# A change to a kernel

A Trainium2 kernel in Tile for eight cores. Each change is traced through the code before it is run; then its result is given, and at the end why.

## The inputs

From the reference program:

~~~python
D_MODEL = 1024
BATCH = 1
SEQ = 256
DEPTH = 2
MEM_LEN = 256
MLA_HEADS = 8
MLA_NOPE = 64
MLA_ROPE = 32
MLA_V = 64
MLA_Q_RANK = 384
MLA_KV_RANK = 256
ROPE_BASE = 10000.0
NSA_HEADS = 8
NSA_KV_HEADS = 2
NSA_GROUP = NSA_HEADS // NSA_KV_HEADS
NSA_DH = 64
CMP_STRIDE = 16
CMP_BLOCK = 2 * CMP_STRIDE
CMP_HIDDEN = 128
SEL_BLOCK = 64
N_SEL = 16
WINDOW = 512
FORCED_SCORE = 1e4
XA_HEADS = 4
XA_DH = D_MODEL // XA_HEADS
D_FF = 2816
CONV_W = 3
QB = 128
DEEPNORM_ALPHA = (2.0 * DEPTH) ** 0.25
DEEPNORM_BETA = (8.0 * DEPTH) ** -0.25
LN_EPS = 1e-5
RMS_EPS = 1e-6
NEG = -1e30
IN_SPLITS = (
    MLA_Q_RANK,
    MLA_KV_RANK,
    MLA_ROPE,
    NSA_HEADS * NSA_DH,
    NSA_KV_HEADS * NSA_DH,
    NSA_KV_HEADS * NSA_DH,
    NSA_KV_HEADS * NSA_DH,
    NSA_KV_HEADS * NSA_DH,
    NSA_KV_HEADS * NSA_DH,
    NSA_KV_HEADS * NSA_DH,
    NSA_HEADS * 3,
)
IN_COLS = sum(IN_SPLITS)
MIX_WIDTH = MLA_HEADS * MLA_V + NSA_HEADS * NSA_DH
~~~

The reference program's inputs, by name, type and shape, before any split over the cores:

~~~text
x: bfloat16 [1, 256, 1024]
mem: bfloat16 [1, 256, 1024]
ln_in_g: bfloat16 [1024]
ln_in_b: bfloat16 [1024]
ln_mem_g: bfloat16 [1024]
ln_mem_b: bfloat16 [1024]
w_in: bfloat16 [2, 1024, 1976]
mla_cq_g: bfloat16 [2, 384]
mla_w_uq: bfloat16 [2, 384, 768]
mla_ckv_g: bfloat16 [2, 256]
mla_w_ukv: bfloat16 [2, 256, 1024]
nsa_pe_k: bfloat16 [2, 32, 64]
nsa_w1_k: bfloat16 [2, 2048, 128]
nsa_b1_k: bfloat16 [2, 128]
nsa_w2_k: bfloat16 [2, 128, 64]
nsa_pe_v: bfloat16 [2, 32, 64]
nsa_w1_v: bfloat16 [2, 2048, 128]
nsa_b1_v: bfloat16 [2, 128]
nsa_w2_v: bfloat16 [2, 128, 64]
w_out: bfloat16 [2, 1024, 1024]
ln1_g: bfloat16 [2, 1024]
ln1_b: bfloat16 [2, 1024]
xa_wq: bfloat16 [2, 1024, 1024]
xa_wkv: bfloat16 [2, 1024, 2048]
xa_wo: bfloat16 [2, 1024, 1024]
ln2_g: bfloat16 [2, 1024]
ln2_b: bfloat16 [2, 1024]
ffn_w_up: bfloat16 [2, 1024, 5632]
ffn_conv_w: bfloat16 [2, 3, 5632]
ffn_conv_b: bfloat16 [2, 5632]
ffn_w_down: bfloat16 [2, 2816, 1024]
ln3_g: bfloat16 [2, 1024]
ln3_b: bfloat16 [2, 1024]
~~~

## The kernel

This version passes the check below. Parts that the changes do not touch are left out, as marked.

~~~python
import numpy as np
import ml_dtypes
from concourse import mybir
import concourse.bass as bass
AF = mybir.ActivationFunctionType
ALU = mybir.AluOpType
AX = mybir.AxisListType
BF = mybir.dt.bfloat16
FH = mybir.dt.float16
F32 = mybir.dt.float32
RG = [list(range(8))]
DEPTH = 3
S = 256
D = 1024
L = 2
ALPHA = (2.0 * L) ** 0.25
LN_EPS = 1e-5
RMS_EPS = 1e-6
NEG = -1e30
FLOOR = -1e29
MLA_SCALE = 96.0 ** -0.5
NSA_SCALE = 64.0 ** -0.5
NC_CMP = 15
C_ID, C_MK = 0, 128
C_END = 256
H_ID, H_ON, H_O1 = 0, 128, 256
H_O5 = 384
H_END = 512
P_B0, P_B1, P_CB = 0, 128, 384
P_END = 416
# ... lines 31 to 67 left out
def input_shard_spec():
    a8 = ("core_a", "core_b", "hbm")
    a4 = ("core_a", "core_b")
    return {
        "x": (None, a8, None),
        "mem": (None, "hbm", None),
        "mla_w_uq": (None, None, a8),
        "mla_w_ukv": (None, None, a8),
        "xa_wo": (None, a4, None),
        "ffn_w_down": (None, a8, None),
    }
def kernel(tc, ins, outs):
# ... lines 80 to 91 left out
    with ExitStack() as es:
        wp = es.enter_context(tc.sbuf_pool(name="wp", bufs=1))
# ... lines 94 to 96 left out
        s1 = es.enter_context(tc.sbuf_pool(name="s1", bufs=1))
        pp = es.enter_context(tc.psum_pool(name="pp", bufs=7))
        pj = es.enter_context(tc.psum_pool(name="pj", bufs=1))
        def ps(shape, dt=F32):
            return pp.tile(shape, dt, tag="ps", name="ps")
        mm = nc.tensor.matmul
        xin = wp.tile([32, D], BF, name="xin")
        nc.scalar.dma_start(out=xin[:], in_=ins["x"][0])
        cst = wp.tile([128, C_END], BF, name="cst")
        nc.sync.dma_start(out=cst[:], in_=ctab[:, :])
        hst = wp.tile([128, H_END], FH, name="hst")
        nc.scalar.dma_start(out=hst[:], in_=htab[:, :])
        memin = wp.tile([128, D], BF, name="memin")
        rowsL = wp.tile([16, 128], BF, name="rowsL")
        rowsM = wp.tile([16, 128], BF, name="rowsM")
        for i, n in enumerate(["ln_in_g", "ln_in_b", "ln_mem_g", "ln_mem_b"]):
            if i == 2:
                nc.scalar.dma_start(out=memin[:], in_=ins["mem"][0])
            nc.scalar.dma_start(out=(rowsL, rowsM)[i // 2][8 * (i % 2):8 * (i % 2) + 8, :],
                                in_=ins[n].rearrange("(c p) -> c p", p=128))
        rowsA = wp.tile([96, 128], BF, name="rowsA")
        rowsC = wp.tile([16, 352], BF, name="rowsC")
        rowsG = wp.tile([14, 128], BF, name="rowsG")
        rowsP = wp.tile([64, 128], BF, name="rowsP")
        kro = wp.tile([128, 64], F32, name="kro")
        per = wp.tile([128, P_END], BF, name="per")
        qtb = wp.tile([128, S], F32, name="qtb")
        W = [dict() for _ in range(L)]
        queue = []
        DI = mybir.DependencyInfo(mybir.DependencyClass.Sync, mybir.DependencyReason.DATA)
        gate_on = []
        mk = {}
        def last_trigger():
            return next(i for i in reversed(nc.cur_bb.bb.instructions)
                        if i.engine == mybir.EngineType.Pool and "Trigger" in type(i).__name__)
        def ld(dst, src):
            i = nc.sync.dma_start(out=dst, in_=src)
            while gate_on:
                tc.add_manual_dep(i.ins, gate_on.pop().name, DI)
            dep = 5 if len(queue) < 24 else DEPTH
            if len(queue) >= dep:
                tc.add_manual_dep(i.ins, queue[-dep].ins.name, DI)
            queue.append(i)
        def ls(dst, src):
            nc.sync.dma_start(out=dst, in_=src)
        def load_lat(l):
            w = W[l]
            win = ins["w_in"][l].rearrange("(k p) n -> p k n", p=128)
            w["lat"] = wp.tile([128, 8, 768], BF, name="w_lat")
            for k in range(0, 8, 2):
                ld(w["lat"][:, k:k + 2, 0:672], win[:, k:k + 2, 0:672])
        def load_attn(l, part=None):
            w = W[l]
            if part != 1:
                load_nsa_a(l)
            if part != 0:
                load_nsa_b(l)
        def load_nsa_a(l):
            w = W[l]
            win = ins["w_in"][l].rearrange("(k p) n -> p k n", p=128)
            w["nsa"] = wp.tile([128, 8, 451], BF, name="w_nsa")
            n = w["nsa"]
            ld(n[:, :, 0:64], win[:, :, bass.ds(pid * 64 + 672, 64)])
            ld(n[:, :, 192:256], win[:, :, bass.ds(g64 + 1440, 64)])
            ld(n[:, :, 256:320], win[:, :, bass.ds(g64 + 1696, 64)])
            if l == 0:
                ld(per[:], ptab[bass.ds(pid, 1)].rearrange("o p f -> p (o f)"))
            ld(n[:, :, 64:128], win[:, :, bass.ds(g64 + 1184, 64)])
            ld(n[:, :, 128:192], win[:, :, bass.ds(g64 + 1312, 64)])
        def load_nsa_b(l):
            w = W[l]
            win = ins["w_in"][l].rearrange("(k p) n -> p k n", p=128)
            n = w["nsa"]
            ld(n[:, :, 320:384], win[:, :, bass.ds(g64 + 1568, 64)])
            ld(n[:, :, 384:448], win[:, :, bass.ds(g64 + 1824, 64)])
            with nc.allow_non_contiguous_dma(reason="gates"):
                ld(n[:, :, 448:451], win[:, :, bass.ds(pid * 3 + 1952, 3)])
            w["uq"] = wp.tile([128, 3, 128], BF, name="w_uq")
            ld(w["uq"][:, :, 0:96], ins["mla_w_uq"][l].rearrange("(k p) n -> p k n", p=128))
            w["ukv"] = wp.tile([128, 2, 128], BF, name="w_ukv")
            ld(w["ukv"][:], ins["mla_w_ukv"][l].rearrange("(k p) n -> p k n", p=128))
            if l == 0:
                for i, n_ in enumerate(["nsa_pe_k", "nsa_pe_v"]):
                    ls(rowsP[32 * i:32 * i + 32, :], ins[n_].rearrange("l (j s) d -> (l j) (s d)", s=2))
                ld(qtb[:], qtab[:, :])
        def load_w1(l, part=None):
            w = W[l]
            if part == 1:
                for i, t in enumerate("kv"):
                    w1 = ins["nsa_w1_" + t][l].rearrange("(j p) n -> p j n", p=128)
                    for q in ((8,), (0, 8))[i]:
                        ld(w["w1"][:, i, q:q + 8], w1[:, q:q + 8])
                return
            w["w1"] = wp.tile([128, 2, 16, 128], BF, name="w_w1")
            w["w2"] = wp.tile([128, 2, 64], BF, name="w_w2")
            for i, t in enumerate("kv"):
                w1 = ins["nsa_w1_" + t][l].rearrange("(j p) n -> p j n", p=128)
                for q in range(0, 16, 8):
                    if part is None or (i == 0 and q == 0):
                        ld(w["w1"][:, i, q:q + 8], w1[:, q:q + 8])
                ls(w["w2"][:, i], ins["nsa_w2_" + t][l])
        def load_wout(l):
            w = W[l]
            w["out"] = wp.tile([128, 8, D], BF, name="w_out")
            wo = ins["w_out"][l]
            for half in range(2):
                v = wo[512 * half:512 * half + 512].rearrange("(h p) n -> p h n", p=64)
                for h in range(0, 8, 4):
                    ld(w["out"][64 * half:64 * half + 64, h:h + 4], v[:, h:h + 4])
        def load_xkv(l):
            w = W[l]
            w["wk"] = wp.tile([128, 8, 256], BF, name="w_xk")
            w["wv"] = wp.tile([128, 8, 256], BF, name="w_xv")
            kv = ins["xa_wkv"][l].rearrange("(k p) n -> p k n", p=128)
            ld(w["wk"][:], kv[:, :, bass.ds(hx256, 256)])
            ld(w["wv"][:], kv[:, :, bass.ds(hx256 + 1024, 256)])
        def load_xo(l):
            w = W[l]
            w["wo"] = wp.tile([128, 2, D], BF, name="w_xo")
            ld(w["wo"][:], ins["xa_wo"][l].rearrange("(k p) n -> p k n", p=128))
        def load_xq(l):
            w = W[l]
            w["wq"] = wp.tile([128, 8, D], BF, name="w_xq")
            v = ins["xa_wq"][l].rearrange("(k p) n -> p k n", p=128)
            for c in range(0, D, 256):
                ld(w["wq"][:, :, c:c + 256], v[:, :, c:c + 256])
        def load_up(l):
            w = W[l]
            w["up"] = wp.tile([128, 8, 704], BF, name="w_up")
            up = ins["ffn_w_up"][l].rearrange("(k p) n -> p k n", p=128)
            for half in range(2):
                for k in range(0, 8, 4):
                    ld(w["up"][:, k:k + 4, 352 * half:352 * half + 352],
                       up[:, k:k + 4, bass.ds(pid * 352 + 2816 * half, 352)])
        def load_dn(l):
            w = W[l]
            w["dn"] = wp.tile([128, 3, D], BF, name="w_dn")
            dn = ins["ffn_w_down"][l]
            ld(w["dn"][:, 0:2, :], dn[0:256].rearrange("(k p) n -> p k n", p=128))
            ld(w["dn"][0:96, 2, :], dn[256:352])
        load_lat(0)
        ls(kro[:], ktab[bass.ds(pid, 1)].rearrange("o p f -> p (o f)"))
        ls(rowsG[0:6, :], ins["mla_cq_g"].rearrange("l (c p) -> (l c) p", p=128))
        ls(rowsG[6:10, :], ins["mla_ckv_g"].rearrange("l (c p) -> (l c) p", p=128))
        ls(rowsG[10:12, :], ins["nsa_b1_k"][:, :])
        ls(rowsG[12:14, :], ins["nsa_b1_v"][:, :])
        load_attn(0)
        load_w1(0, 0)
        epsT = wp.tile([128, 2], F32, name="epsT")
        lg = wp.tile([128, 6, 32], F32, name="lg")
        peT = wp.tile([128, 64], BF, name="peT")
        ident = cst[:, C_ID:C_ID + 128]
        mask = cst[:, C_MK:C_MK + 128]
        identh = hst[:, H_ID:H_ID + 128]
        onesD = hst[:, H_ON:H_ON + 128]
        ones1 = hst[:, H_O1:H_O1 + 128]
        ones5 = hst[:, H_O5:H_O5 + 128]
        V, A, T = nc.vector, nc.scalar, nc.tensor
        PROD = ((0, 0), (0, 1), (1, 0))
        def lnexp():
            tc.keep_in_program_order(A.preload_act_table_set("natural_log_exp_and_others"))
        def bc(ap, n):
            return ap.unsqueeze(2).to_broadcast([ap.shape[0], ap.shape[1], n])
        def col(rows, P, nm, w_=128, off=0):
            p = ps([w_, P], BF)
            T.transpose(p[:], rows[0:P, off:off + w_], ident[0:P, 0:P])
            c = wp.tile([128, P], F32, name=nm)
            V.tensor_copy(c[0:w_, :], p[:])
            return c
        def allgather(dst, src, stream=None):
            with tc.collective(replica_groups=RG, shared_outs=[dst], sems=1, stream=stream) as cc:
                inc = cc.remote_dma_broadcast_einops(dst, src, remote_sem=cc.sems[0], repeat="R p f -> S p R f")
                cc.wait_inc(cc.sems[0], inc, acquire=[dst])
        def alltoall(dst, src, stream=None):
            with tc.collective(replica_groups=RG, shared_outs=[dst], sems=1, stream=stream) as cc:
                inc = cc.remote_dma_broadcast_einops(dst, src, remote_sem=cc.sems[0], rearrange="R p S f -> S p R f")
                cc.wait_inc(cc.sems[0], inc, acquire=[dst])
        def prep_attn(l):
            w = W[l]
            la = w["lat"]
            V.tensor_copy(la[:, :, 672:704], la[:, :, 640:672])
            for o in (704, 736):
                V.tensor_copy(la[:, :, o:o + 16], la[:, :, 656:672])
                V.tensor_copy(la[:, :, o + 16:o + 32], la[:, :, 640:656])
        def prep_uq(l):
            w = W[l]
            V.tensor_copy(w["uq"][:, :, 96:112], w["uq"][:, :, 80:96])
            V.tensor_copy(w["uq"][:, :, 112:128], w["uq"][:, :, 64:80])
        def hb_mm(l):
            w = W[l]
            w["hbp"] = hb = ps([128, 2])
            for i in range(2):
                for j in range(16):
                    mm(hb[:, i:i + 1], w["w1"][:, i, j, :], peT[:, 32 * i + 16 * l + j:32 * i + 16 * l + j + 1],
                       start=(j == 0), stop=(j == 15))
        def hb_add(l):
            w = W[l]
            w["hb"] = w2.tile([128, 2], F32, name="hb")
            V.tensor_tensor(w["hb"][:, 0:1], w["hbp"][:, 0:1], colG[:, 10 + l:11 + l], op=ALU.add)
            V.tensor_tensor(w["hb"][:, 1:2], w["hbp"][:, 1:2], colG[:, 12 + l:13 + l], op=ALU.add)
        def ln_stats(y, st, ys, lo, hi):
            r = slice(lo, hi)
            A.activation(ys[:, r, 1, :], y[:, r], AF.Square, scale=0.25)
            V.tensor_copy(ys[:, r, 0, :], y[:, r])
            for c in range(lo, hi):
                mm(st[:].rearrange("p a b -> p (a b)"), onesD, ys[:, c].rearrange("p a b -> p (a b)"),
                   start=(c == 0), stop=(c == 7))
        def ln_tail(y, st, g, b_, final=False, mid=None, in_psum=False):
            m2 = sb.tile([128, 32], F32, name="lnm2")
            A.activation(m2[:], st[:, 0, :], AF.Square)
            var = sb.tile([128, 32], F32, name="lnvar")
            V.scalar_tensor_tensor(var[:], st[:, 1, :], 16.0, m2[:], op0=ALU.mult, op1=ALU.subtract)
            yc = sb.tile([128, 8, 32], F32, name="lnyc")
            mu = st[:, 0:1, :]
            if in_psum:
                mus = sb.tile([128, 1, 32], F32, name="lnmu")
# ... lines 313 to 315 left out
            rs = sb.tile([128, 1, 32], F32, name="lnrs")
# ... lines 317 to 322 left out
            if final:
                xb = sb.tile([128, 8, 32], BF, name="xb")
# ... lines 325 to 328 left out
            hl = sb.tile([128, 2, 8, 32], FH, name="xhl")
            mk["hi"] = V.tensor_tensor(hl[:, 0], yc[:], bc(b_, 32), op=ALU.add).ins
            o = sb.tile([128, 8, 32], F32, name="lno")
# ... lines 332 to 335 left out
        def mem_norm():
            st = s1.tile([128, 2, 6], F32, name="stm")
            for i in range(2):
                V.bn_stats(out=st[:, i, :], in_=memin[:, 512 * i:512 * i + 512])
            mv = s1.tile([128, 2], F32, name="mvm")
            V.bn_aggr(out=mv[:], in_=st[:].rearrange("p a b -> p (a b)"))
            rs = s1.tile([128, 1], F32, name="rsm")
            A.activation(rs[:], mv[:, 1:2], AF.Ln, bias=epsT[:, 0:1], scale=1.0)
            A.activation(rs[:], rs[:], AF.Exp, scale=-0.5)
            mem["n"] = s1.tile([128, D], F32, name="fsend")
            V.tensor_scalar(mem["n"][:], memin[:], mv[:, 0:1], rs[:, 0:1], op0=ALU.subtract, op1=ALU.mult)
            mem["i"] = s1.tile([128, 128], F32, name="i32")
            V.tensor_copy(mem["i"][:], identh)
            mem["h"] = wp.tile([128, 8, 128], FH, name="memh")
            mem["l"] = wp.tile([128, 8, 128], FH, name="meml")
        def mem_T():
            mem["p"] = []
            for hh in range(2):
                pm = ps([128, 4, 128])
                for c in range(4):
                    cc_ = 4 * hh + c
                    T.transpose(pm[:, c, :], mem["n"][:, 128 * cc_:128 * cc_ + 128], mem["i"][:])
                mem["p"].append(pm)
        def mem_out():
            m32 = mem["m"]
            P = nc.gpsimd
            for hh in range(2):
                r = slice(4 * hh, 4 * hh + 4)
                P.tensor_tensor(m32[:, r], m32[:, r], bc(colM[:, r], 128), op=ALU.mult)
                P.tensor_tensor(m32[:, r], m32[:, r], bc(colM[:, 8 + 4 * hh:12 + 4 * hh], 128), op=ALU.add)
                P.tensor_copy(mem["h"][:, r], m32[:, r])
                P.tensor_tensor(mem["l"][:, r], m32[:, r], mem["h"][:, r], op=ALU.subtract)
        def xa_proj(l, key, p=None, ms=(0, 1)):
            w = W[l]
            if p is None:
                p = ps([128, 2, 128])
            for m in ms:
                for k in range(8):
                    for i, t in enumerate("hl"):
                        mm(p[:, m, :], w[key][:, k, 128 * m:128 * m + 128], mem[t][:, k, :],
                           start=(k == 0 and i == 0), stop=(k == 7 and i == 1))
            return p
        def xa_k_out(l, p):
            w = W[l]
            w["ks"] = s1.tile([128, 2, 2, 128], FH, name="ksend")
            A.activation(w["ks"][:, :, 0, :], p[:], AF.Copy, scale=1.0 / 16)
            V.scalar_tensor_tensor(w["ks"][:, :, 1, :], p[:], 1.0 / 16, w["ks"][:, :, 0, :],
                                   op0=ALU.mult, op1=ALU.subtract)
        def xa_v_out(l, p):
            W[l]["vT"] = s1.tile([128, 2, 128], FH, name="xvT")
            A.copy(W[l]["vT"][:], p[:])
        def xa_b(l):
            w = W[l]
            res = []
            for hh in range(2):
                p = ps([128, 512])
                for m in range(2):
                    mm(p[:], w["vT"][:, m, :], w["wo"][:, m, 512 * hh:512 * hh + 512], start=(m == 0), stop=(m == 1))
                res.append(p)
            return res
        def xa_b_out(l, res):
            w = W[l]
            w["bs"] = s1.tile([128, D], FH, name="bsend")
            A.copy(w["bs"][:, 0:512], res[0][:])
            A.copy(w["bs"][:, 512:1024], res[1][:])
        def gather_k(l):
            w = W[l]
            w["K"] = wp.tile([128, 8, 512], FH, name="K_all")
            allgather(w["K"][:], w["ks"][:].rearrange("p m a t -> p (m a t)"), stream="xa")
        def gather_b(l):
            w = W[l]
            w["B"] = [wp.tile([128, 8, 512], FH, name="B_all%d" % q) for q in range(2)]
            for q in range(2):
                allgather(w["B"][q][:], w["bs"][:, 512 * q:512 * q + 512], stream="xb%d" % q)
        def sm_max(sc, scale):
            mx = s4.tile([128, 2], F32, name="smx")
            V.reduce_max(mx[:, 0:1], sc[:, 0:128], axis=AX.X)
            V.reduce_max(mx[:, 1:2], sc[:, 128:384], axis=AX.X)
            nm = s4.tile([128, 2], F32, name="snm")
            V.tensor_scalar(nm[:], mx[:], FLOOR, -scale, op0=ALU.max, op1=ALU.mult)
            return nm
        def sm_exp(sc, nm, scale):
            p = s4.tile([128, 384], FH, name="sp128")
            d = s4.tile([128, 2], F32, name="sd")
            A.activation(p[:, 0:128], sc[:, 0:128], AF.Exp, bias=nm[:, 0:1], scale=scale, accum_out=d[:, 0:1])
            A.activation(p[:, 128:384], sc[:, 128:384], AF.Exp, bias=nm[:, 1:2], scale=scale, accum_out=d[:, 1:2])
            return p, d
        def sm_norm(pd, gate=None):
            p, d = pd
            r = s4.tile([128, 2], F32, name="sr")
            if gate is not None:
                V.scalar_tensor_tensor(r[:], d[:], 1e-30, gate, op0=ALU.max, op1=ALU.mult)
            else:
                V.tensor_scalar(r[:], d[:], 1e-30, None, op0=ALU.max)
            V.reciprocal(r[:], r[:])
            pn = sb.tile([128, 384], FH, name="spn128")
            V.tensor_scalar(pn[:, 0:128], p[:, 0:128], r[:, 0:1], None, op0=ALU.mult)
            V.tensor_scalar(pn[:, 128:384], p[:, 128:384], r[:, 1:2], None, op0=ALU.mult)
            return pn
        def pT_mm(pn):
            t = ps([128, 384], FH)
            for i in range(3):
                T.transpose(t[:, 128 * i:128 * i + 128], pn[:, 128 * i:128 * i + 128], identh)
            return t
        def pT_out(t, i):
            s_ = s1.tile([128, 384], FH, name="pT%d" % i)
            if i <= 1:
                A.copy(s_[:], t[:])
            else:
                V.tensor_copy(s_[:], t[:])
            return s_
        colC = []
        def ccol(t, r, rows=128):
            return colC[t][0:rows, r:r + 1]
# ... lines 450 to 455 left out
        junk = pj.tile([128, 256], F32, name="junk")
        def fill(us):
            for _ in range(int(us / 0.107)):
                mm(junk[:], identh, hst[:, 0:256], start=True, stop=True)
        pt = ps([128, 8, 32], BF)
        for c in range(8):
            T.transpose(pt[:, c, :], xin[:, 128 * c:128 * c + 128], ident[0:32, 0:32])
        st = ps([128, 2, 32])
        ys = sb.tile([128, 8, 2, 32], FH, name="lnys")
# ... lines 465 to 471 left out
        for l in range(L):
            w = W[l]
            n = w["nsa"]
            xall = s1.tile([128, 8, 256], FH, name="xall")
            allgather(xall[:], xhl[:, 0].rearrange("p c t -> p (c t)"))
            if l == 1:
                gate_on.append(mk["hi"])
                load_w1(1, 1)
            xa4 = xall[:].rearrange("p r (c t) -> p r c t", t=32)
            def q_proj():
                p = ps([128, 256])
                for k in range(8):
                    for a in range(2):
                        mm(p[64 * a:64 * a + 64, :], n[:, k, 0:64], xa4[:, :, k, :], start=(k == 0), stop=(k == 7))
                return p
            def kk_proj():
                p = ps([128, 256])
                for k in range(8):
                    mm(p[:], n[:, k, 192:320], xa4[:, :, k, :], start=(k == 0), stop=(k == 7))
                return p
            lat = ps([128, 7, 2, 32])
            for m in range(7):
                o = (128 * m) if m < 5 else (576 if m == 5 else 640)
                for k in range(8):
                    mm(lat[:, m].rearrange("p a b -> p (a b)"), w["lat"][:, k, o:o + 128],
# ... lines 497 to 500 left out
            l32 = s1.tile([128, 7, 32], F32, name="l32")
            A.copy(l32[:], lat[:, :, 1, :])
            V.tensor_tensor(l32[:], lat[:, :, 0, :], l32[:], op=ALU.add)
            sql = sb.tile([128, 5, 32], FH, name="sql")
# ... lines 505 to 508 left out
            for c in range(5):
                mm(ss[:, 0 if c < 3 else 1, :], ones1 if c < 3 else ones5, sql[:, c, :], start=(c in (0, 3)), stop=(c in (2, 4)))
            rsl = sb.tile([128, 2, 32], F32, name="rsl")
            qk = s1.tile([128, 256], FH, name="qT")
            A.copy(qk[:], pq_[:])
            if l == 1:
                pkk = kk_proj()
            A.activation(rsl[:], ss[:], AF.Ln, bias=epsT[:, 1:2], scale=256.0 / 384)
            A.activation(rsl[:], rsl[:], AF.Exp, scale=-0.5)
            kk = s1.tile([128, 256], FH, name="kkT")
            A.copy(kk[:], pkk[:])
            kt = sb.tile([128, 2, 32], F32, name="krt")
            V.tensor_tensor(kt[64:128], l32[64:128, 5:7, :], kro[64:128].rearrange("p (a b) -> p a b", a=2),
                            op=ALU.mult)
            V.tensor_tensor(lg[64:128, 5, :], kt[64:128, 0, :], kt[64:128, 1, :], op=ALU.add)
            V.tensor_tensor(lg[:, 0:3, :], lg[:, 0:3, :], rsl[:, 0:1, :].to_broadcast([128, 3, 32]), op=ALU.mult)
            V.tensor_tensor(lg[:, 3:5, :], lg[:, 3:5, :], rsl[:, 1:2, :].to_broadcast([128, 2, 32]), op=ALU.mult)
            lsend = sb.tile([128, 6, 2, 32], FH, name="lsend")
            A.copy(lsend[:, :, 0, :], lg[:])
            mk["lo"] = V.tensor_tensor(lsend[:, :, 1, :], lg[:], lsend[:, :, 0, :], op=ALU.subtract).ins
            if l == 0:
                colM = col(rowsM, 16, "colM")
                mem_T()
                prep_uq(0)
                pp_ = ps([128, 64], BF)
                T.transpose(pp_[:], rowsP[:], ident[0:64, 0:64])
                A.copy(peT[:], pp_[:])
            lall = s1.tile([128, 8, 384], FH, name="lall")
            allgather(lall[:], lsend[:].rearrange("p c a t -> p (c a t)"), stream="lat")
            la4 = lall[:].rearrange("p r (c a t) -> p r c a t", t=32, a=2)
            if l == 0:
                gate_on.append(mk["lo"])
                load_w1(0, 1)
                for i, n_ in enumerate(["ln1_g", "ln1_b", "ln2_g", "ln2_b", "ln3_g", "ln3_b"]):
                    ls(rowsA[16 * i:16 * i + 16, :], ins[n_].rearrange("l (c p) -> (l c) p", p=128))
                load_xkv(0)
                load_xo(0)
                load_wout(0)
                for half in range(2):
                    ls(rowsC[6 * half:6 * half + 6, :],
                       ins["ffn_conv_w"][:, :, bass.ds(pid * 352 + 2816 * half, 352)].rearrange("l t f -> (l t) f"))
                    ls(rowsC[12 + 2 * half:14 + 2 * half, :],
                       ins["ffn_conv_b"][:, bass.ds(pid * 352 + 2816 * half, 352)])
            if l == 1:
                gate_on.append(mk["lo"])
                load_wout(1)
                load_xo(1)
                with tc.issue_after(last_trigger()):
                    gather_k(1)
            kev = s1.tile([128, 2, 8, 16], FH, name="kev")
            def kv_mm(i):
                p = ps([128, 256])
                for k in range(8):
                    for a in range(2):
                        mm(p[64 * a:64 * a + 64, :], n[:, k, 64 + 64 * i:128 + 64 * i], xa4[:, :, k, :],
                           start=(k == 0), stop=(k == 7))
                return p
            def kv_out(i, p):
                v = p[:].rearrange("p (n j s) -> p s j n", s=2, j=8)
                A.copy(kev[0:64, i], v[0:64, 0])
                V.tensor_copy(kev[64:128, i], v[64:128, 1])
            def gelu_a(hk):
                u = sb.tile([128, 2, 15], F32, name="gu")
                V.tensor_tensor(u[:], hk[:], bc(w["hb"][:], 15), op=ALU.add)
                u2 = sb.tile([128, 2, 15], F32, name="gu2")
                V.scalar_tensor_tensor(u2[:], u[:], 0.044715, u[:], op0=ALU.mult, op1=ALU.mult)
                V.scalar_tensor_tensor(u2[:], u2[:], 1.0, u[:], op0=ALU.add, op1=ALU.mult)
                V.tensor_scalar(u2[:], u2[:], -50.0, None, op0=ALU.max)
                th = sb.tile([128, 2, 15], F32, name="gth")
                return u, (th, u2)
            def gelu_e(u, t2):
                A.activation(t2[0][:], t2[1][:], AF.Exp, scale=-2.0 * float(np.sqrt(2.0 / np.pi)))
            def gelu_fin(u, th):
                V.tensor_scalar(th[:], th[:], 1.0, None, op0=ALU.add)
                gb = sb.tile([128, 2, 15], FH, name="ggb")
                V.reciprocal(th[:], th[:])
                V.tensor_tensor(gb[:], u[:], th[:], op=ALU.mult)
                return gb
            def cmp_kv(gb):
                pk = ps([64, 15])
                mm(pk[:], w["w2"][:, 0, :], gb[:, 0, :], start=True, stop=True)
                pv = ps([15, 64])
                mm(pv[:], gb[:, 1, :], w["w2"][:, 1, :], start=True, stop=True)
                kcT = sb.tile([64, 15], FH, name="kcT")
                A.copy(kcT[:], pk[:])
                vc = sb.tile([15, 64], FH, name="vc")
                V.tensor_copy(vc[:], pv[:])
                return kcT, vc
            def cmp_scores(kcT):
                sc = ps([128, 32])
                for i in range(2):
                    mm(sc[:, 16 * i:16 * i + 15], qk[0:64, 128 * i:128 * i + 128], kcT[:], start=True, stop=False)
                    mm(sc[:, 16 * i:16 * i + 15], ident, per[:, P_CB + 16 * i:P_CB + 16 * i + 15],
                       start=False, stop=True)
                return sc
            def cmp_max(sc):
                mx = s4.tile([128, 2], F32, name="smx")
                scv = sc[:].rearrange("p (i n) -> p i n", n=16)
                V.reduce_max(mx[:], scv[:, :, 0:15], axis=AX.X)
                nm = s4.tile([128, 2], F32, name="snm")
                V.tensor_scalar(nm[:], mx[:], FLOOR, -NSA_SCALE, op0=ALU.max, op1=ALU.mult)
                return nm
            def cmp_exp(sc):
                return cmp_ex(sc, cmp_max(sc))
            def cmp_ex(sc, nm):
                scv = sc[:].rearrange("p (i n) -> p i n", n=16)
                pcm = sb.tile([128, 2, 15], F32, name="pcm")
                d = s4.tile([128, 2], F32, name="sd")
                for i in range(2):
                    A.activation(pcm[:, i, :], scv[:, i, 0:15], AF.Exp, bias=nm[:, i:i + 1], scale=NSA_SCALE,
                                 accum_out=d[:, i:i + 1])
                return pcm, d
            def cmp_norm(pcm, d):
                r = s4.tile([128, 2, 1], F32, name="sr2c")
                V.scalar_tensor_tensor(r[:, :, 0], d[:], 1e-30, gate[:, :, 0], op0=ALU.max, op1=ALU.mult)
                V.reciprocal(r[:, :, 0], r[:, :, 0])
                pcn = sb.tile([128, 2, 15], FH, name="pcn")
                V.tensor_tensor(pcn[:], pcm[:], r[:].to_broadcast([128, 2, 15]), op=ALU.mult)
                return pcn
            def cmp_T(pcn):
                tcm = ps([15, 2, 128], FH)
                for i in range(2):
                    T.transpose(tcm[:, i, :], pcn[:, i, :], identh)
                pTc = s1.tile([15, 256], FH, name="pTc")
                A.copy(pTc[:], tcm[:].rearrange("p a b -> p (a b)"))
                return pTc
            def hk_mm(kev):
                hk = ps([128, 2, 15])
                for i in range(2):
                    for j in range(16):
                        rhs = kev[:, i, j, 0:15] if j < 8 else kev[:, i, j - 8, 1:16]
                        mm(hk[:, i, :], w["w1"][:, i, j, :], rhs, start=(j == 0), stop=(j == 15))
                return hk
            def pv_nsa(br, pT):
                vv = vn[:, :, 64 * br:64 * br + 64]
                mm(oN[64:128, :], vv[:, 0, :], pT[:, 0:256], start=(br == 0), stop=False)
                mm(oN[64:128, 128:256], vv[:, 1, :], pT[:, 256:384], start=False, stop=False)
            scs = []
            for br in range(2):
                sc = ps([128, 384])
                r0 = 64 * br
                mm(sc[:, 0:128], qk[r0:r0 + 64, 0:128], kk[r0:r0 + 64, 0:128], start=True, stop=False)
                mm(sc[:, 0:128], ident, per[:, P_B0:P_B0 + 128], start=False, stop=True)
                mm(sc[:, 128:384], qk[r0:r0 + 64, 128:256], kk[r0:r0 + 64, :], start=True, stop=False)
                mm(sc[:, 128:384], ident, per[:, P_B1:P_B1 + 256], start=False, stop=True)
                scs.append(sc)
            nmS = sm_max(scs[0], NSA_SCALE)
            pdS = sm_exp(scs[0], nmS, NSA_SCALE)
            nmW = sm_max(scs[1], NSA_SCALE)
            if l == 0:
                mem["m"] = s1.tile([128, 8, 128], F32, name="fall")
                V.tensor_copy(mem["m"][:, 4:8], mem["p"][1][:])
            pdW = sm_exp(scs[1], nmW, NSA_SCALE)
            if l == 0:
                A.copy(mem["m"][:, 0:4], mem["p"][0][:])
                mem_out()
            vn = s1.tile([128, 2, 128], FH, name="vn")
            gt = sb.tile([128, 2, 3], F32, name="gt")
            for i in range(2):
                p = ps([128, 131])
                for k in range(8):
                    for q in range(4):
                        mm(p[32 * q:32 * q + 32, :], xa4[:, 4 * i + q, k, :], n[:, k, 320:451],
                           start=(k == 0), stop=(k == 7))
                A.copy(vn[:, i, :], p[:, 0:128])
                V.tensor_scalar(gt[:, i, :], p[:, 128:131], -80.0, None, op0=ALU.max)
            gate = sb.tile([128, 2, 3], F32, name="gate")
# ... lines 676 to 678 left out
            pvc = kv_mm(1)
            pnS = sm_norm(pdS, gate[:, :, 1])
            kv_out(0, pkc)
            pnW = sm_norm(pdW, gate[:, :, 2])
            kv_out(1, pvc)
            if l == 1:
                hb_mm(1)
                hb_add(1)
                hk = hk_mm(kev)
                u, th = gelu_a(hk)
                gelu_e(u, th)
            km = [s1.tile([128, 256], FH, name="km%d" % a) for a in range(2)]
            for a in range(2):
# ... lines 692 to 707 left out
                            mm(pvm[32 * q:32 * q + 32, i, :], la4[:, 4 * i + q, 3 + c, a, :], w["ukv"][:, c, 64:128],
                               start=(c == 0 and a == 0), stop=(c == 1 and a == 1))
            q32 = s1.tile([128, 256], F32, name="q32")
            V.tensor_tensor(q32[:], pq[:], qtb[:], op=ALU.mult)
            qm = [s1.tile([128, 256], FH, name="qm%d" % a) for a in range(2)]
            A.copy(qm[0][:], q32[:])
            A.copy(km[0][0:64, :], pk[:])
            V.tensor_tensor(qm[1][:], q32[:], qm[0][:], op=ALU.subtract)
            V.tensor_tensor(km[1][0:64, :], pk[:], km[0][0:64, :], op=ALU.subtract)
            vm = [s1.tile([128, 2, 64], FH, name="vm%d" % a) for a in range(2)]
            A.copy(vm[0][:], pvm[:])
            tS = pT_mm(pnS)
            scm = ps([128, 384])
            for a, b in PROD:
                mm(scm[:, 0:128], qm[a][:, 0:128], km[b][:, 0:128], start=(a + b == 0), stop=False)
            mm(scm[:, 0:128], ident, mask, start=False, stop=True)
            for a, b in PROD:
                mm(scm[:, 128:384], qm[a][:, 128:256], km[b][:], start=(a + b == 0), stop=False)
            mm(scm[:, 256:384], ident, mask, start=False, stop=True)
            tW = pT_mm(pnW)
            V.tensor_tensor(vm[1][:], pvm[:], vm[0][:], op=ALU.subtract)
            pTS = pT_out(tS, 0)
            pTW = pT_out(tW, 1)
            if l == 1:
                gb = gelu_fin(u, th[0])
            nmM = sm_max(scm, MLA_SCALE)
            if l == 1:
                kcT, vc = cmp_kv(gb)
                scc = cmp_scores(kcT)
            pdM = sm_exp(scm, nmM, MLA_SCALE)
            if l == 0:
                hb_mm(0)
                hk = hk_mm(kev)
                hb_add(0)
                u, th = gelu_a(hk)
                gelu_e(u, th)
                pnM = sm_norm(pdM)
            oN = ps([128, 256])
            pv_nsa(0, pTS)
            pv_nsa(1, pTW)
            if l == 0:
                gb = gelu_fin(u, th[0])
                tM = pT_mm(pnM)
                kcT, vc = cmp_kv(gb)
                scc = cmp_scores(kcT)
                pcm, dcm = cmp_exp(scc)
                pk_ = xa_proj(0, "wk", ms=(0,))
                pcn = cmp_norm(pcm, dcm)
                pTM = pT_out(tM, 2)
            else:
                nmC = cmp_max(scc)
                pcm, dcm = cmp_ex(scc, nmC)
                pnM = sm_norm(pdM)
                pcn = cmp_norm(pcm, dcm)
                tM = pT_mm(pnM)
                pTM = pT_out(tM, 2)
                pTc = cmp_T(pcn)
            oT = ps([128, 256])
            for a in range(2):
                mm(oT[0:64, :], vm[a][:, 0, :], pTM[:, 0:256], start=(a == 0), stop=False)
                mm(oT[0:64, 128:256], vm[a][:, 1, :], pTM[:, 256:384], start=False, stop=(a == 1))
            if l == 0:
                pTc = cmp_T(pcn)
            mm(oN[64:128, :], vc[:], pTc[:], start=False, stop=True)
            osend = s1.tile([128, 8, 2, 32], FH, name="osend")
            for rows, src in ((slice(0, 64), oT), (slice(64, 128), oN)):
                sv = src[rows].rearrange("p (s t) -> p s t", t=32)
                A.copy(osend[rows, :, 0, :], sv)
                mk["o"] = V.tensor_tensor(osend[rows, :, 1, :], sv, osend[rows, :, 0, :], op=ALU.subtract).ins
            oall = s1.tile([128, 8, 64], FH, name="oall")
            alltoall(oall[:], osend[:].rearrange("p s a t -> p s (a t)"))
            if l == 0:
                colA = col(rowsA, 96, "colA")
            gate_on.append(mk["o"])
            load_xq(l)
            if l == 0:
# ... lines 784 to 786 left out
                pv_ = xa_proj(0, "wv", ms=(0,))
            else:
                bps1 = xa_b(1)
                fill(0.8)
            y32 = sb.tile([128, 8, 32], F32, name="y32")
            st = ps([128, 2, 32])
            ys = sb.tile([128, 8, 2, 32], FH, name="lnys")
# ... lines 794 to 807 left out
            def mid():
                if l == 0:
# ... lines 810 to 817 left out
                    fill(0.3)
                else:
                    xa_b_out(1, bps1)
                    gather_b(1)
# ... lines 822 to 830 left out
            qx = [s1.tile([128, 8, 32], FH, name="qx%d" % a) for a in range(3)]
            A.copy(qx[0][:], qp[:, :, 0, :])
            V.tensor_tensor(qx[1][:], qp[:, :, 0, :], qx[0][:], op=ALU.subtract)
            A.copy(qx[2][:], qp[:, :, 1, :])
            K4 = w["K"][:].rearrange("p r (m a t) -> p r m a t", m=2, a=2)
            sc = ps([128, 256])
            n_ = 0
            for a, b in ((0, 0), (0, 1), (1, 0), (2, 0)):
                for m in range(2):
                    for h in range(4):
                        mm(sc[32 * h:32 * h + 32, :], qx[a][:, 2 * h + m, :], K4[:, 2 * h:2 * h + 2, m, b, :],
                           start=(n_ == 0), stop=(n_ == 7))
                    n_ += 1
            fill(1.6)
            mx = sb.tile([128, 1], F32, name="xmx")
            V.reduce_max(mx[:], sc[:], axis=AX.X)
            nm = sb.tile([128, 1], F32, name="xnm")
            V.tensor_scalar(nm[:], mx[:], -1.0, None, op0=ALU.mult)
            px = s1.tile([128, 256], FH, name="px")
            d = sb.tile([128, 1], F32, name="xd")
            A.activation(px[:], sc[:], AF.Exp, bias=nm[:, 0:1], scale=1.0, accum_out=d[:])
            r = sb.tile([128, 1], F32, name="xr")
            V.reciprocal(r[:], d[:])
            pxn = s1.tile([128, 256], FH, name="pxn")
# ... lines 855 to 858 left out
            pxT = s1.tile([128, 2, 128], FH, name="pxT")
            V.tensor_copy(pxT[:], t[:])
            y32 = sb.tile([128, 8, 32], F32, name="y32")
            st = ps([128, 2, 32])
            ys = sb.tile([128, 8, 2, 32], FH, name="lnys")
# ... lines 864 to 880 left out
            x2all = s1.tile([128, 8, 256], FH, name="xall")
# ... lines 882 to 889 left out
            if l == 0:
                for t_ in range(3):
                    colC.append(col(rowsC, 16, "colC%d" % t_, 128 if t_ < 2 else 96, 128 * t_))
            hT = s1.tile([128, 3, 256], FH, name="hT")
            ups = []
            def up_mm(t_, half):
                M = 128 if t_ < 2 else 96
                o = 352 * half + 128 * t_
                p = ps([128, 256])
                for k in range(8):
                    mm(p[0:M, :], w["up"][:, k, o:o + M], x24[:, :, k, :], start=(k == 0), stop=(k == 7))
                rr = 6 * half + 3 * l
                v2 = s4.tile([128, 256], F32, name="cv2")
                A.activation(v2[0:M, :], p[0:M, :], AF.Identity, scale=ccol(t_, rr + 2, M),
                             bias=ccol(t_, 12 + 2 * half + l, M))
                return p, v2
            def conv(t_, half, pv):
                M = 128 if t_ < 2 else 96
                p, v2 = pv
                rr = 6 * half + 3 * l
                V.scalar_tensor_tensor(v2[0:M, 1:256], p[0:M, 0:255], ccol(t_, rr + 1, M), v2[0:M, 1:256],
                                       op0=ALU.mult, op1=ALU.add)
                V.scalar_tensor_tensor(v2[0:M, 2:256], p[0:M, 0:254], ccol(t_, rr, M), v2[0:M, 2:256],
                                       op0=ALU.mult, op1=ALU.add)
                return v2
            def silu(t_, gv):
                M = 128 if t_ < 2 else 96
                gg = sb.tile([128, 256], F32, name="gg")
                A.activation(gg[0:M, :], gv[0:M, :], AF.Silu)
                return gg
            def glu(t_, gg, av):
                M = 128 if t_ < 2 else 96
                (V if t_ == 2 else nc.gpsimd).tensor_tensor(hT[0:M, t_, :], gg[0:M, :], av[0:M, :], op=ALU.mult)
            pg = up_mm(0, 1)
            pa_ = up_mm(0, 0)
            for t_ in range(3):
                gv = conv(t_, 1, pg)
                if t_ < 2:
                    pg = up_mm(t_ + 1, 1)
                gg = silu(t_, gv)
                av = conv(t_, 0, pa_)
                if t_ < 2:
                    pa_ = up_mm(t_ + 1, 0)
                glu(t_, gg, av)
            lnexp()
            fsend = s1.tile([128, 8, 256], FH, name="fsend")
            dps = [ps([128, 256]) for _ in range(6)]
            def dn_mm(c, k):
                K = 128 if k < 2 else 96
                mm(dps[c][:], w["dn"][0:K, k, 128 * c:128 * c + 128], hT[0:K, k, :], start=(k == 0), stop=(k == 2))
# ... lines 940 to 942 left out
            for c in range(8):
# ... lines 944 to 947 left out
                dn_mm(c, 2)
                dst = fsend[:, :, 32 * c:32 * c + 32]
                src = dps[c][:].rearrange("p (s t) -> p s t", t=32)
                if c % 2:
                    mk["f"] = V.tensor_copy(dst, src).ins
                else:
                    A.copy(dst, src)
            fall = s1.tile([128, 8, 256], FH, name="fall")
            alltoall(fall[:], fsend[:])
            if l == 0:
                pk_ = xa_proj(1, "wk")
                xa_k_out(1, pk_)
                pv_ = xa_proj(1, "wv", ms=(0,))
            else:
                fill(2.4)
            if l == 0:
# ... lines 964 to 973 left out
            y32 = sb.tile([128, 8, 32], F32, name="y32")
            st = ps([128, 2, 32])
            ys = sb.tile([128, 8, 2, 32], FH, name="lnys")
# ... lines 977 to 981 left out
            if l == 0:
# ... lines 983 to 987 left out
                prep_uq(1)
            else:
                xb = ln_tail(y32[:], st, g_, b_, final=True)
        on = wp.tile([32, D], BF, name="xin")
        for q in range(2):
            po = ps([32, 512], BF)
            for c in range(4):
                T.transpose(po[:, 128 * c:128 * c + 128], xb[:, 4 * q + c, :], ident)
            o2 = on[:, 512 * q:512 * q + 512]
            if q == 0:
                A.copy(o2, po[:])
            else:
                V.tensor_copy(o2, po[:])
            og = wp.tile([32, 8, 512], BF, name="B_all%d" % q)
            allgather(og[:], o2, stream=None if q == 0 else "lat")
            nc.sync.dma_start(out=out[0, :, 512 * q:512 * q + 512].rearrange("(r p) n -> p r n", p=32), in_=og[:])
~~~

## The check

Each version is built for the chip and then run in the instruction-level simulator with its race detector on. The run must end, and the outputs must be finite and agree with the reference within bounds. A version can fail by a data race, a semaphore race, a deadlock, NaN or inf, wrong values, a read of memory that it has not written, or a refusal by the build. The simulator fills memory that was never written with NaN and refuses most reads of bytes that still belong to an earlier tile. Tile gives a tile its slot at its first write; tiles of one tag take their slots in the order in which the code first writes them, while other ready work may be reordered; a deadlock over slots is found when the kernel is built.

## Change 1, to the kernel above

~~~diff
--- before.py
+++ after.py
@@ -117,7 +117,7 @@
         rowsA = wp.tile([96, 128], BF, name="rowsA")
         rowsC = wp.tile([16, 352], BF, name="rowsC")
         rowsG = wp.tile([14, 128], BF, name="rowsG")
-        rowsP = wp.tile([64, 128], BF, name="rowsP")
+        rowsP = wp.tile([32, 256], BF, name="rowsP")
         kro = wp.tile([128, 64], F32, name="kro")
         per = wp.tile([128, P_END], BF, name="per")
         qtb = wp.tile([128, S], F32, name="qtb")
@@ -177,23 +177,23 @@
             ld(w["ukv"][:], ins["mla_w_ukv"][l].rearrange("(k p) n -> p k n", p=128))
             if l == 0:
                 for i, n_ in enumerate(["nsa_pe_k", "nsa_pe_v"]):
-                    ls(rowsP[32 * i:32 * i + 32, :], ins[n_].rearrange("l (j s) d -> (l j) (s d)", s=2))
+                    ls(rowsP[16 * i:16 * i + 16, :], ins[n_].rearrange("l (j s) d -> (l j) (s d)", s=4))
                 ld(qtb[:], qtab[:, :])
         def load_w1(l, part=None):
             w = W[l]
             if part == 1:
                 for i, t in enumerate("kv"):
-                    w1 = ins["nsa_w1_" + t][l].rearrange("(j p) n -> p j n", p=128)
-                    for q in ((8,), (0, 8))[i]:
-                        ld(w["w1"][:, i, q:q + 8], w1[:, q:q + 8])
+                    w1 = ins["nsa_w1_" + t][l].rearrange("(j p q) n -> p j (q n)", p=128, q=2)
+                    for q in ((4,), (0, 4))[i]:
+                        ld(w["w1"][:, i, q:q + 4], w1[:, q:q + 4])
                 return
-            w["w1"] = wp.tile([128, 2, 16, 128], BF, name="w_w1")
+            w["w1"] = wp.tile([128, 2, 8, 256], BF, name="w_w1")
             w["w2"] = wp.tile([128, 2, 64], BF, name="w_w2")
             for i, t in enumerate("kv"):
-                w1 = ins["nsa_w1_" + t][l].rearrange("(j p) n -> p j n", p=128)
-                for q in range(0, 16, 8):
+                w1 = ins["nsa_w1_" + t][l].rearrange("(j p q) n -> p j (q n)", p=128, q=2)
+                for q in range(0, 8, 4):
                     if part is None or (i == 0 and q == 0):
-                        ld(w["w1"][:, i, q:q + 8], w1[:, q:q + 8])
+                        ld(w["w1"][:, i, q:q + 4], w1[:, q:q + 4])
                 ls(w["w2"][:, i], ins["nsa_w2_" + t][l])
         def load_wout(l):
             w = W[l]
@@ -244,7 +244,7 @@
         load_w1(0, 0)
         epsT = wp.tile([128, 2], F32, name="epsT")
         lg = wp.tile([128, 6, 32], F32, name="lg")
-        peT = wp.tile([128, 64], BF, name="peT")
+        peT = wp.tile([128, 2, 32], BF, name="peT")
         ident = cst[:, C_ID:C_ID + 128]
         mask = cst[:, C_MK:C_MK + 128]
         identh = hst[:, H_ID:H_ID + 128]
@@ -287,8 +287,9 @@
             w["hbp"] = hb = ps([128, 2])
             for i in range(2):
                 for j in range(16):
-                    mm(hb[:, i:i + 1], w["w1"][:, i, j, :], peT[:, 32 * i + 16 * l + j:32 * i + 16 * l + j + 1],
-                       start=(j == 0), stop=(j == 15))
+                    c_ = 16 * i + 8 * l + j // 2
+                    mm(hb[:, i:i + 1], w["w1"][:, i, j // 2, 128 * (j % 2):128 * (j % 2) + 128],
+                       peT[:, j % 2, c_:c_ + 1], start=(j == 0), stop=(j == 15))
         def hb_add(l):
             w = W[l]
             w["hb"] = w2.tile([128, 2], F32, name="hb")
@@ -530,8 +531,9 @@
                 colM = col(rowsM, 16, "colM")
                 mem_T()
                 prep_uq(0)
-                pp_ = ps([128, 64], BF)
-                T.transpose(pp_[:], rowsP[:], ident[0:64, 0:64])
+                pp_ = ps([128, 2, 32], BF)
+                for t_ in range(2):
+                    T.transpose(pp_[:, t_, :], rowsP[:].rearrange("p (q t) -> p t q", t=2)[:, t_, :], ident[0:32, 0:32])
                 A.copy(peT[:], pp_[:])
             lall = s1.tile([128, 8, 384], FH, name="lall")
             allgather(lall[:], lsend[:].rearrange("p c a t -> p (c a t)"), stream="lat")
@@ -555,18 +557,25 @@
                 load_xo(1)
                 with tc.issue_after(last_trigger()):
                     gather_k(1)
-            kev = s1.tile([128, 2, 8, 16], FH, name="kev")
+            kev = s1.tile([128, 2, 2, 4, 16], FH, name="kev")
             def kv_mm(i):
                 p = ps([128, 256])
                 for k in range(8):
                     for a in range(2):
-                        mm(p[64 * a:64 * a + 64, :], n[:, k, 64 + 64 * i:128 + 64 * i], xa4[:, :, k, :],
+                        mm(p[64 * a:64 * a + 64, :], n[:, k, 64 + 64 * i:128 + 64 * i].rearrange("p (e t) -> p t e", t=2),
+                           xa4[:, :, k, :],
                            start=(k == 0), stop=(k == 7))
                 return p
             def kv_out(i, p):
-                v = p[:].rearrange("p (n j s) -> p s j n", s=2, j=8)
-                A.copy(kev[0:64, i], v[0:64, 0])
-                V.tensor_copy(kev[64:128, i], v[64:128, 1])
+                v = p[:].rearrange("p (n j s) -> p s j n", s=4, j=4)
+                for s_ in range(4):
+                    for t_ in range(2):
+                        o = 64 * (s_ // 2) + 32 * t_
+                        dst, src = kev[32 * s_:32 * s_ + 32, i, t_], v[o:o + 32, s_]
+                        if s_ % 2:
+                            V.tensor_copy(dst, src)
+                        else:
+                            A.copy(dst, src)
             def gelu_a(hk):
                 u = sb.tile([128, 2, 15], F32, name="gu")
                 V.tensor_tensor(u[:], hk[:], bc(w["hb"][:], 15), op=ALU.add)
@@ -636,8 +645,9 @@
                 hk = ps([128, 2, 15])
                 for i in range(2):
                     for j in range(16):
-                        rhs = kev[:, i, j, 0:15] if j < 8 else kev[:, i, j - 8, 1:16]
-                        mm(hk[:, i, :], w["w1"][:, i, j, :], rhs, start=(j == 0), stop=(j == 15))
+                        jj, t_ = j // 2, j % 2
+                        rhs = kev[:, i, t_, jj, 0:15] if jj < 4 else kev[:, i, t_, jj - 4, 1:16]
+                        mm(hk[:, i, :], w["w1"][:, i, jj, 128 * t_:128 * t_ + 128], rhs, start=(j == 0), stop=(j == 15))
                 return hk
             def pv_nsa(br, pT):
                 vv = vn[:, :, 64 * br:64 * br + 64]
@@ -716,6 +726,9 @@
             V.tensor_tensor(km[1][0:64, :], pk[:], km[0][0:64, :], op=ALU.subtract)
             vm = [s1.tile([128, 2, 64], FH, name="vm%d" % a) for a in range(2)]
             A.copy(vm[0][:], pvm[:])
+            if l == 0:
+                hb_mm(0)
+                hk = hk_mm(kev)
             tS = pT_mm(pnS)
             scm = ps([128, 384])
             for a, b in PROD:
@@ -726,48 +739,36 @@
             mm(scm[:, 256:384], ident, mask, start=False, stop=True)
             tW = pT_mm(pnW)
             V.tensor_tensor(vm[1][:], pvm[:], vm[0][:], op=ALU.subtract)
-            pTS = pT_out(tS, 0)
-            pTW = pT_out(tW, 1)
-            if l == 1:
-                gb = gelu_fin(u, th[0])
-            nmM = sm_max(scm, MLA_SCALE)
-            if l == 1:
-                kcT, vc = cmp_kv(gb)
-                scc = cmp_scores(kcT)
-            pdM = sm_exp(scm, nmM, MLA_SCALE)
-            if l == 0:
-                hb_mm(0)
-                hk = hk_mm(kev)
+            if l == 0:
                 hb_add(0)
                 u, th = gelu_a(hk)
+            pTS = pT_out(tS, 0)
+            if l == 0:
                 gelu_e(u, th)
-                pnM = sm_norm(pdM)
+                nmM = sm_max(scm, MLA_SCALE)
+            pTW = pT_out(tW, 1)
+            gb = gelu_fin(u, th[0])
+            if l == 1:
+                nmM = sm_max(scm, MLA_SCALE)
+            kcT, vc = cmp_kv(gb)
+            scc = cmp_scores(kcT)
+            pdM = sm_exp(scm, nmM, MLA_SCALE)
             oN = ps([128, 256])
             pv_nsa(0, pTS)
             pv_nsa(1, pTW)
-            if l == 0:
-                gb = gelu_fin(u, th[0])
-                tM = pT_mm(pnM)
-                kcT, vc = cmp_kv(gb)
-                scc = cmp_scores(kcT)
-                pcm, dcm = cmp_exp(scc)
+            nmC = cmp_max(scc)
+            pcm, dcm = cmp_ex(scc, nmC)
+            pnM = sm_norm(pdM)
+            pcn = cmp_norm(pcm, dcm)
+            if l == 0:
                 pk_ = xa_proj(0, "wk", ms=(0,))
-                pcn = cmp_norm(pcm, dcm)
-                pTM = pT_out(tM, 2)
-            else:
-                nmC = cmp_max(scc)
-                pcm, dcm = cmp_ex(scc, nmC)
-                pnM = sm_norm(pdM)
-                pcn = cmp_norm(pcm, dcm)
-                tM = pT_mm(pnM)
-                pTM = pT_out(tM, 2)
-                pTc = cmp_T(pcn)
+            tM = pT_mm(pnM)
+            pTM = pT_out(tM, 2)
+            pTc = cmp_T(pcn)
             oT = ps([128, 256])
             for a in range(2):
                 mm(oT[0:64, :], vm[a][:, 0, :], pTM[:, 0:256], start=(a == 0), stop=False)
                 mm(oT[0:64, 128:256], vm[a][:, 1, :], pTM[:, 256:384], start=False, stop=(a == 1))
-            if l == 0:
-                pTc = cmp_T(pcn)
             mm(oN[64:128, :], vc[:], pTc[:], start=False, stop=True)
             osend = s1.tile([128, 8, 2, 32], FH, name="osend")
             for rows, src in ((slice(0, 64), oT), (slice(64, 128), oN)):
~~~

### Trace

1. The hunks in order.
 - `rowsP`: `[64, 128]` becomes `[32, 256]` (pool `wp`).
 - The `nsa_pe` loads use `s=4` and 16 partitions each. The `w1` loads use `"(j p q) n -> p j (q n)"`, with tile `[128, 2, 8, 256]`.
 - `peT`: `[128, 64]` becomes `[128, 2, 32]`.
 - `hb_mm`: new indices into `w1` and `peT`.
 - `peT` transpose: two strided transposes into one PSUM tile (tag `ps`).
 - `kev`: `[128, 2, 2, 4, 16]`. `kv_mm` takes permuted weight columns, and `kv_out` makes eight copies of 32 partitions.
 - `hk_mm`: new indices.
 - Layer 0: `hb_mm(0)` and `hk_mm(kev)` move ahead of `tS`. `hb_add`, `gelu_a`, `gelu_e`, `gelu_fin`, `cmp_kv` and `cmp_scores` move earlier. `pnM`, `tM` and `pTc` move.

2. Does the `w1` row map agree with the other operand? A row f of `w1` is position*64 + e. With q=2 and p=128, f = 256j + 2p + q. The remainder f % 256 is 64s + e, so p = 32s + e//2, q = e%2 and position = 4j + s. Row 0 gives j=0, p=0, q=0. Row 1000 gives j=3, remainder 232, p=116, q=0, that is s=3, e=40. Row 2047 gives j=7, p=127, q=1. Free index `128*q + n` picks the parity block. Two adjacent rows of 128 elements are contiguous in DRAM, so `(q n)` merges into a 512-byte run.

3. Are all `w1` slices loaded? Part 0 loads i=0, q=0, which is j 0..3. Part 1 loads `((4,), (0, 4))[i]`: i=0 j 4..7, then i=1 j 0..3 and 4..7. All 16 blocks are present, and the number of `ld` calls is unchanged, so the `queue[-dep]` chain keeps its length. The part-0 load for layer 1 is in left-out lines.

4. Position embedding. `rowsP[16 * i:16 * i + 16]` holds row 16i + 8l + j, with column f % 256. For i=1, l=1, j=7 the row is 31, the last. The view `"p (q t) -> p t q"` with t=2 gives column 2q + t, so the transpose puts partition q = 32s + e//2 into block t. That equals the `w1` map. Input `[32, 128]`, identity 32x32 and output `[128, 32]` agree.
 - Is the bf16 transpose output legal? The Trainium skill's PSUM page says such a transpose writes slots in pairs as words, right where runs are even and start on 4 bytes. Runs are 32 elements, at byte 0 and byte 64. The second transpose clears only bits, not the first one's data. `A.copy(peT[:], pp_[:])` has matching shapes.

5. `hb_mm`. For j=0: block 0, parity 0, column 16i + 8l. For j=7: jj=3, parity 1. For j=15: jj=7, parity 1, column 16i + 8l + 7. Sixteen steps cover eight blocks by two parities, with start at 0 and stop at 15. Column i=1 starts after column i=0 is finished, so its clearing of bits harms no open sum.

6. `kv_mm`. The stationary slice of 64 columns becomes `[128, 2, 32]` in order t, e: output row 32t + m holds e = 2m + t, and a=0,1 repeats it at rows 0 and 64. The output has 64 partitions and 256 columns, and the moving operand is 8x32. Can a stationary operand have two free dimensions? The Trainium skill's SBUF page describes an operand as partitions from dim 0 plus step/count pairs along the partition. Here dim 0 still steps one row, and the later dims step 1 and 2 elements inside it. So the hardware form is expressible. A shape check of the builder on this is not visible and is the residual doubt.

7. `kv_out`. Token = 16n + 4j + s under `"p (n j s) -> p s j n"`. The source rows are `o = 64 * (s_ // 2) + 32 * t_`, the destination rows 32s.
 - s=0,t=0: 0 to 0. s=0,t=1: 32 to 0. s=1,t=0: 0 to 32. s=2,t=1: 96 to 64. s=3,t=1: 96 to 96.
 - Each source row o + m holds e = 2m + t, landing at partition 32s + m in block t, exactly the `w1` map. Shapes are `[32, 4, 16]` on both sides.
 - All four s by two t by both i are written, so no NaN remains in `kev`.
 - Are input and output in different quadrants legal? Starts are multiples of 32 with 32 rows. The VectorE page treats an instruction's input and output start quadrants separately, and its hang condition needs two SBUF tensor inputs. These copies have one PSUM input.
 - Do ScalarE (s even) and VectorE (s odd) collide in one bank? They read the same quadrants: s=0 and s=1 both read rows 0 to 63. Concurrent reads would be a collision, but Tile's bank tracking orders two engines on the same bank within one tensor. No unordered pair remains.

8. `hk_mm`. Block n spans tokens 16n to 16n+31. jj 0..3 reads `kev[:, i, t_, jj, 0:15]`, jj 4..7 reads `jj - 4, 1:16`. For j=0: jj=0, t=0. For j=9: jj=4, t=1, reading index 0 with n shifted by one, token 16(n+1)+s, position 16+s: correct. For j=15: jj=7, index 3, position 28+s. The maps match.

9. Slots of `ps` (7) in layer 0. The order of first writes is now the MLA tiles (`pq`, `pk`, `pvm`), `hbp`, `hk`, `tS`, `scm`, `tW`, then `pk`/`pv` of `cmp_kv`, `scc`, `oN`, the `xa_proj` tile, `tM`, `tcm`, `oT`.
 - Eight tiles stand from `pq` to `tW`. Does the eighth wait on a reader that needs it? `pq` is freed by `q32`, and `pk` by the two `km` writes. Neither needs `tW`.
 - `hbp` is freed by `hb_add` (needs `colG`, already in use), and `hk` by the first op of `gelu_a`. Neither needs a later PSUM tile.
 - `tS`, `tW` and `scm` are freed by their copies and softmax.
 - Late on, `oN` and the `xa_proj` tile stay, with `tM`, `tcm` and `oT`: five, plus `scc` briefly. No cycle closes.

10. Moved names in layer 0. `hb_add(0)` writes `w["hb"]` before `gelu_a` reads it. `u, th` precede `gelu_e` and `gelu_fin`; `nmM` is set in both branches before `sm_exp`. `gb` precedes `cmp_kv`; `pnM` and `pcn` are set before `tM` and `pTc`. `hk_mm` follows both `kv_out` calls, and `hb_mm(0)` follows the `peT` copy and `load_w1(0, 1)`. That load is gated only on `mk["lo"]`, already issued. The order of `sd`, `smx` and `snm` tiles is still S, W, M, C. Layer 1 keeps its old sequence.

11. Accumulation in `oN`: `start=(br == 0)` opens it, and the final `vc` product closes it. Everything interleaved is in other tiles, hence other banks. `oT` is unaffected by `pTc` coming earlier.

12. Space: `rowsP` grows by 256 bytes per partition. `w1`, `peT` and `kev` keep their sizes. The total cannot be formed from the printed lines.

13. Weighing. Every remapping agrees on p = 32s + e//2 and parity e%2, and the reorder has no slot cycle. The riskiest new access is the quadrant-shifting copy in `kv_out`, closed by `o = 64 * (s_ // 2) + 32 * t_` with 32-row starts and one input. What remains is a builder refusal of the three-dimensional stationary operand. The forecast is a pass.

Verdict before the run: it passes the check (chance of passing: 83 in 100).

### Result

The version was refused by the build.

~~~text
AssertionError: matmul: the stationary operand (lhsT) lowers to [[3608, 128], [1, 2], [2, 32]], which must be a [K, M] pattern with exactly one free dimension (got 3 dims including the partition dim); slice or rearrange lhsT so its free dims merge (the compiler back end: "RHS AP can only have one free dimension")
~~~

## Trying a fix

The message describes the stationary operand of `kv_mm`. `[3608, 128]` is the partition dim: one row of `w_nsa` is 8 * 451 = 3608 elements. `[1, 2]` is t and `[2, 32]` is e, from the added `.rearrange("p (e t) -> p t e", t=2)`. Steps 1 and 2 in that order cannot merge, so the 64 columns keep two free dims where one is allowed. Step 6 left this check open. `kv_out` needs output row 32t + m to hold e = 2m + t, so each parity can be its own product: 32 columns at step 2, written to quadrant 2a + t. Restoring the plain slice would break the match with `w1`. The stationary slices of `hb_mm` and `hk_mm` and each `rowsP` transpose input already have one free dim.

~~~diff
--- before.py
+++ after.py
@@ -562,6 +562,7 @@
                 p = ps([128, 256])
                 for k in range(8):
-                    for a in range(2):
-                        mm(p[64 * a:64 * a + 64, :], n[:, k, 64 + 64 * i:128 + 64 * i].rearrange("p (e t) -> p t e", t=2),
+                    for a in range(4):
+                        mm(p[32 * a:32 * a + 32, :],
+                           n[:, k, 64 + 64 * i:128 + 64 * i].rearrange("p (e t) -> p t e", t=2)[:, a % 2, :],
                            xa4[:, :, k, :],
                            start=(k == 0), stop=(k == 7))
~~~

Each stationary operand becomes `[[3608, 128], [2, 32]]`, with one free dim. The four outputs start at rows 0, 32, 64 and 96, as the gate products already do, so each accumulates in its own quadrant with its own start and stop. No tile is added; each `kv_mm` grows from 16 to 32 products. The refusal may have hidden a fault in `kv_out`, the slot order or the space total; the recounted maps make that unlikely. Chance of passing: 86 in 100.

The patched version passed the check.

The run confirms that the split products build and give values within bounds; the patched version was not run on a chip. The patch cures the fault for the check and gives up no part of the change, at the price of 16 more products per `kv_mm`. Rows 64 to 127 still repeat rows 0 to 63, so two products per k would do if `kv_out` read from `32 * t_`.

## Why change 1 failed

The deciding rule comes from the build's message: the stationary operand must have exactly one free dimension. Two free dimensions merge only if the outer step equals the inner step times the inner count, here 2 × 32 = 64; the outer step is 1. Before the change, `kv_mm` took the plain slice `n[:, k, 64 + 64 * i:128 + 64 * i]`, one run with step 1, which kept it within the rule.

On a chip. The build refuses this version, so no program exists and nothing reaches a chip.

The trace in hindsight. Step 6 went wrong. It derived the right shape, then concluded that "the hardware form is expressible" from the SBUF page's general operand layout. It noted that a builder check was unseen, and step 13 still forecast a pass. The general layout does not settle what the stationary operand may be. The printed code gave a warning, though not the rule: in every printed `mm` call of the kernel before the change, lhsT has one free dimension, such as `n[:, k, 192:320]` or `w["w1"][:, i, j, :]`, while multi-dimensional patterns such as `xa4[:, :, k, :]` stand on the moving side. Testing whether the new steps merge takes one line of arithmetic.

Step 9 counts eight tiles from `pq` to `tW` correctly (`pq`, `pk`, `pvm`, `hbp`, `hk`, `tS`, `scm` and `tW`), but it starts there without asking whether `ps` tiles are still held from before, so its "No cycle closes" was not fully shown. The patched version keeps that order and builds.

Step 10 is wrong that the `load_w1(0, 1)` load is "gated only on `mk["lo"]`". `ld` also ties each load of `load_w1(0, 1)` to an earlier one through `queue[-dep]`, and only the first `ld` after `gate_on.append` takes the gate itself. Those earlier loads come before it in the code and wait on nothing that it supplies, so this does no harm here.

To carry over. When a change permutes or splits the columns of a matmul's stationary operand, write out its step and count pairs and test whether the free dimensions merge into one. A stepped slice with one product per parity stays within that limit.
